# A change to a kernel

A Trainium2 kernel in raw Bass. Each change is traced through the code before it is run; then its result is given, and at the end why.

## The inputs

From the reference program:

~~~python
D_MODEL = 1024
BATCH = 1
SEQ = 256
DEPTH = 2
N_MIXERS = 2
N_MOBA = (DEPTH + 1) // 2
N_GDN = DEPTH // 2
MOBA_HEAD_DIM = 128
MOBA_HEADS = D_MODEL // MOBA_HEAD_DIM
MOBA_WIDTH = MOBA_HEADS * MOBA_HEAD_DIM
MOBA_BLOCK = 256
MOBA_TOP_K = 3
MOBA_Q_CHUNK = 64
MOBA_IN = 4 * MOBA_WIDTH
GDN_HEAD_DIM = 128
GDN_HEADS = D_MODEL // GDN_HEAD_DIM
GDN_WIDTH = GDN_HEADS * GDN_HEAD_DIM
GDN_CONV = 4
GDN_CHUNK = 64
GDN_IN = 4 * GDN_WIDTH + 2 * GDN_HEADS
DEEPNORM_ALPHA = (2.0 * DEPTH) ** 0.25
DEEPNORM_BETA = (8.0 * DEPTH) ** -0.25
LN_EPS = 1e-5
RMS_EPS = 1e-6
L2_EPS = 1e-6
ADA_INIT_SCALE = 0.1
NEG = -1e30
DEPTH_2 = 1
F32 = jnp.float32
EPS = 1e-6
MEM_LEN = 256
GRID_W = 64
CONV_W = 3
ML_HEADS = 4
ML_HEAD_DIM = 128
ML_WIDTH = ML_HEADS * ML_HEAD_DIM
ML_CHUNK = 64
NA_HEADS = 8
NA_HEAD_DIM = 64
NA_WIDTH = NA_HEADS * NA_HEAD_DIM
NA_WIN_ROWS_MAX = 8
NA_WIN_COLS = 16
XA_HEADS = 4
XA_HEAD_DIM = 128
XA_WIDTH = XA_HEADS * XA_HEAD_DIM
N_BRANCHES = 3
D_FF = 2816
def setup_inputs(seed=0):
    out = dict(first_inputs(seed))
    for name, value in second_inputs(seed + 1).items():
        if name != "x":
            out[name + "_2"] = value
    return out
def setup_inputs(seed=0):
    import zlib
    import numpy as np
    out = dict(_drawn_inputs(seed))
    spreads = {}
    factors = {'ln_g': 3.083,
     'gdn_norm_w': 25.836,
     'b_ml_igate_2': 64.0,
     'b_ml_conv_2': 21.582,
     'ml_norm_g_2': 19.131,
     'na_rpb_2': 28.637,
     'mem_norm_g_2': 8.0,
     'b_merge_gate_2': 8.0,
     'b_ffn_conv_2': 20.674,
     'ln_b': 4.091,
     'ffn_norm_g_2': 5.72}
    for name, (base, spread) in spreads.items():
        noise = np.random.default_rng([zlib.crc32(name.encode()), seed]).standard_normal(out[name].shape)
        drawn = base * np.exp(spread * noise) if base else spread * noise
        out[name] = __import__('jax').numpy.asarray(drawn.astype(out[name].dtype))
    for name, factor in factors.items():
        out[name] = (out[name] * factor).astype(out[name].dtype)
    return out
~~~

## The kernel

This version passes the check below. Parts that the changes do not touch are left out, as marked.

~~~python
from contextlib import ExitStack
import numpy as np
import concourse.bass as bass
from concourse import mybir
F32 = mybir.dt.float32
F32R = mybir.dt.float32r
ALU = mybir.AluOpType
ACT = mybir.ActivationFunctionType
X = mybir.AxisListType.X
P = 128
D = 1024
KT = D // P
S = 256
NEG = -1e30
DEPTH = 2
ALPHA = (2.0 * DEPTH) ** 0.25
LN_EPS = 1e-5
EPS = 1e-6
FF = 2816
FT = FF // P
UNIT = 8
GROUP = 4
PAIR = 2
RAW = 4
ADA = 48
LEVELS = 7
STAGES = [("moba_in", 32), ("moba_out", 8), ("gdn_in", 32), ("gdn_out", 8),
          ("mem_kv", 8), ("w_in", 32), ("merge", 24), ("branch", 12), ("w_out", 8), ("ffn_up", 44),
          ("ffn_down", FT)]
FIRST = {}
_n = 0
for _name, _count in STAGES:
    FIRST[_name] = _n
    _n += _count
# ... lines 35 to 43 stand in the diff
COUNT = dict(STAGES)
# ... lines 45 to 52 stand in the diff
          ("merge_b", 24), ("ffn_norm", 8), ("ffn_conv", 66), ("ffn_conv_b", 22),
          ("a_log", 1), ("dt_bias", 1), ("b_ig", 1), ("b_fg", 1)]
PCOL = {}
# ... lines 56 to 62 left out
CCOL = {}
# ... lines 64 to 68 left out
ML_ROWS = 36
def build(nc, io):
    ctx = ExitStack()
    with ctx:
        _program(nc, io, ctx)
def _program(nc, io, ctx):
# ... lines 75 to 81 stand in the diff
        ("_centred", "_scaled", "_x"): [("ln0", KT), ("ln1", KT)],
# ... lines 83 to 90 left out
    for kinds, order in turns.items():
        for kind in kinds:
            at = 0
# ... lines 94 to 97 left out
    def sem(name):
        name = shared.get(name, name)
        if name not in sems:
            sems[name] = ctx.enter_context(nc.semaphore(name))
        return sems[name]
    def after(name, n):
        return sem(name), n + start.get(name, 0)
# ... lines 105 to 107 left out
    in_hi = sb("in_hi", [P, FT, S], F32R)
    in_lo = sb("in_lo", [P, FT, S], F32R)
    x_t = sb("x_t", [P, KT, S])
    proj = sb("proj", [P, 32, S])
# ... lines 112 to 115 left out
    cs = sb("cs", [P, KT])
    mod = sb("mod", [P, 2, 24])
    stat = sb("stat", [P, 2, S])
    ln_bias = sb("ln_bias", [P, 2, KT])
    rows = sb("rows", [ML_ROWS, 6, S])
# ... lines 121 to 123 left out
    small = sb("small", [P, 2, 16])
    work = sb("work", [P, 5 * 1024])
    memkv = sb("memkv", [P, 8, S])
    mem_vnat = sb("mem_vnat", [P, 2, 4 * P])
    ps = ctx.enter_context(nc.psum_tensor("ps", [P, 8, 512], F32))
    def area(at, *shape, of=work):
        v = of[:, at:at + int(np.prod(shape))]
# ... lines 131 to 141 stand in the diff
    fbuf = [area(2048 + 512 * u, 2, S) for u in range(2)]
    eb = [area(2048, 4, S), area(1024, 4, S)]
    ml_vnat = area(0, 2, 4 * P)
    wsum = area(3584, 2, S)
# ... lines 146 to 160 left out
    y_nat = proj[:, 0:KT, :].rearrange("p (t a) b -> p t (a b)", t=2)
# ... lines 162 to 165 left out
    ones = consts[:, CCOL["fw"]:CCOL["fw"] + P]
# ... lines 167 to 169 left out
    def param(name, k=0, n=1, rows_=P):
        return params[0:rows_, PCOL[name] + k:PCOL[name] + k + n]
# ... lines 172 to 174 left out
    def half(bank, k):
        return ps[:, bank, k * S:(k + 1) * S]
    def flat(t):
        return t.rearrange("p a b -> p (a b)")
    loaded, hi_done, lo_done, unit_done, taken = (sem(n) for n in
        ("pair_loaded", "unit_hi", "unit_lo", "unit_multiplied", "bank_taken"))
    def all_taken(name, n=None):
        return GROUP + FIRST[name] + (COUNT[name] if n is None else n)
    block = ctx.enter_context(nc.Block())
    @block.sync
    def _(sp):
        sp.dma_start(params[:], io["params"]).then_inc(sem("params_in"), 16)
        def load(g, src, i=None):
            at = 0 if i is None else i
            if i is not None or g >= RAW:
                sp.wait_ge(lo_done, at * RAW * PAIR + PAIR * (g - RAW + 1))
            sp.dma_start(raw[:, g % RAW, :], src).then_inc(sem(f"slot_in{g % RAW}"), 16)
            if i is not None or g >= 2:
                sp.wait_ge(sem(f"slot_in{(g - 2) % RAW}"), at * 16 + 16 * ((g - 2) // RAW + 1))
                sp.sem_inc(loaded, 1)
# ... lines 195 to 203 left out
        for g in range(2):
            load(g, io["moba_first"][g])
        load(2, io["ada_first"][0])
        sp.dma_start(x_t[:], io["x_t"]).then_inc(sem("x_in"), 16)
        for g in range(3, 10):
# ... lines 209 to 215 stand in the diff
            if start == 0:
                sp.dma_start(consts[:], io["consts"]).then_inc(sem("consts_in"), 16)
# ... lines 218 to 234 stand in the diff
            load_stage(name, head, (pairs - head) // RAW * RAW)
            done = head + (pairs - head) // RAW * RAW
            load_stage(name, done, pairs - done)
        for g in (137, 138):
            sp.wait_ge(sem(f"slot_in{g % RAW}"), 16 * (g // RAW + 1))
            sp.sem_inc(loaded, 1)
# ... lines 241 to 246 left out
    def _(pe):
# ... lines 248 to 300 left out
        def keep_warm(n, bank):
            for _ in range(n):
                pe.matmul(half(bank, 0), ident, consts[:, 0:S], start=True, stop=True)
        def sum_tiles(out, src, ready, name, tiles=KT):
            for k in range(tiles):
                pe.wait_ge(*after(ready, k + 1))
                mm = pe.matmul(out, ones, src[:, k, :], start=(k == 0), stop=(k == tiles - 1))
            mm.then_inc(sem(name), 1)
        def transposes(src, tiles, banks, name, per_bank=2):
# ... lines 310 to 359 left out
        def add_partitions(chunks, name):
            for c in chunks:
                for n in range(KT):
                    mm = pe.matmul(ps[:, 7, c * KT + n:c * KT + n + 1], acc[:, c, n * P:(n + 1) * P], ones[:, 0:1],
                                   start=True, stop=True)
            mm.then_inc(sem(name), 1)
# ... lines 366 to 396 left out
        for p in range(KT):
            ada_products(p)
            if p == 1:
                pe.wait_ge(lo_done, 3)
# ... lines 401 to 404 left out
        pe.wait_ge(lo_done, 4)
        unit(3)
# ... lines 407 to 414 stand in the diff
            for c in range(2):
                mm = pe.transpose(ps[:, bank, c * P:(c + 1) * P], proj[:, 24 + t, c * P:(c + 1) * P], ident)
# ... lines 417 to 432 left out
        high_tile("in1", 7, base=8)
# ... lines 434 to 449 stand in the diff
            mm = pe.matmul(ps[0:40, 6, 0:S], gdn_wg[:, k, :], h_t[:, k, :], start=(k == 0), stop=(k == KT - 1))
        mm.then_inc(sem("gdn_gates"), 1)
        project("gdn_in", None, first_group=1, groups=5)
# ... lines 453 to 471 left out
        for n in range(8):
            u = n % GROUP
            pe.wait_ge(lo_done, LOADED["gdn_in"] + 24 + n + 1)
            pe.wait_ge(taken, FIRST["gdn_in"] + 24 + n + 1)
# ... lines 476 to 483 stand in the diff
        pe.wait_ge(*after("gdn_silu", 6))
        pe.wait_ge(taken, all_taken("gdn_in"))
        for sg in range(2):
# ... lines 487 to 575 left out
            for q, c, p, j, t0, t1 in each():
# ... lines 577 to 580 left out
                if q % 2:
# ... lines 582 to 594 stand in the diff
        first_units("w_in", "in5")
        for k in range(KT):
            mm = pe.matmul(ps[0:64 + ML_ROWS, 6, 0:S], ml_wg[:, k, :], h_t[:, k, :], start=(k == 0), stop=(k == KT - 1))
        mm.then_inc(sem("ml_gates"), 1)
        project("w_in", None, first_group=1, groups=3)
        pe.wait_ge(taken, all_taken("w_in", 16))
# ... lines 601 to 650 left out
        pe.wait_ge(taken, all_taken("w_in", 28))
        transposes(proj[:, 24:28, :], 4, (4, 5), "na_v")
        pe.wait_ge(*after("ml_hsq", 4))
        for h in range(4):
# ... lines 655 to 661 stand in the diff
        attention("na", 8, lambda h: proj[64 * (h % 2):64 * (h % 2) + 64, 16 + h // 2, :],
# ... lines 663 to 665 left out
        pe.wait_ge(taken, all_taken("w_in"))
# ... lines 667 to 682 left out
        def seed(n):
            pe.wait_ge(taken, all_taken("w_out", n + 1))
            for t in range(2):
                pe.matmul(ps[:, 4 + 2 * t + n // 4, (n % 4) * P:(n % 4 + 1) * P], x_t[:, n, t * P:(t + 1) * P], ident,
# ... lines 687 to 696 stand in the diff
        def down(k, t):
# ... lines 698 to 718 left out
    def _(act):
        act_in = [0]
        def link(ins):
            act_in[0] += 1
            ins.then_inc(sem("act_chain"), 1)
            act.wait_ge(*after("act_chain", act_in[0]))
# ... lines 725 to 734 left out
        def high(name, n):
            if FIRST[name] + n >= GROUP:
                act.wait_ge(unit_done, FIRST[name] + n - GROUP + 1)
            high_part(place(name, n), n % GROUP)
# ... lines 739 to 746 left out
        def plain(dst):
            def evac(i, u):
                act.copy(dst[:, bass.ds(i * GROUP + u, 1), :], ps[:, u:u + 1, 0:S]).then_inc(taken, 1)
            return evac
        def split(tag, tiles, src, ready, ready_at, base=0):
            for k in range(tiles):
# ... lines 753 to 770 stand in the diff
        act.wait_ge(*after("params_in", 16))
        act.activation(cs[:], param("c", 0, 8), ACT.Silu).then_inc(sem("cs_ready"), 1)
        act.wait_ge(*after("cs_ready", 1))
        for n in range(GROUP):
            high("moba_in", n)
        for k in range(KT):
            act.wait_ge(sem("ada_rows"), k + 1)
            if k >= 2:
# ... lines 779 to 785 stand in the diff
            act.copy(dst, half(n % GROUP, 0)).then_inc(taken, 1)
# ... lines 787 to 795 left out
        def attention(name, heads, finish, beside=None, round_next=None):
            for h in range(heads + 1):
                if h < heads:
                    act.wait_ge(*after(f"{name}_max", h + 1))
                    for qt in range(2):
                        act.activation(lg[name][h % 2][:, qt, :], lg[name][h % 2][:, qt, :], ACT.Exp,
                                       bias=small[:, 0, 4 * (h % 2) + qt:4 * (h % 2) + qt + 1],
# ... lines 803 to 840 left out
        def moba_finish(h):
            act.wait_ge(*after("moba_out", h + 1))
            act.copy(in_hi[:, 8 + h, :], gated[h % 2]).then_inc(sem("in1_hi"), 1)
# ... lines 844 to 846 left out
        for n in range(KT):
            high("moba_out", n + GROUP)
        squares("ln0", x_t, "ln0_centred")
        root("ln0", LN_EPS)
# ... lines 851 to 857 stand in the diff
                act.copy(in_hi[:, k - 1, :], h_t[:, k - 1, :]).then_inc(sem("in2_hi"), 1)
        def evac_conv(i, u):
            act.wait_ge(*after("conv_free", i * GROUP + (u + 1)))
            act.copy(cin[u][:, 3:3 + S], ps[:, u, 0:S])
            act.activation(proj[:, bass.ds(i * GROUP + u, 1), :], ps[:, u:u + 1, 0:S], ACT.Copy,
                           scale=params[:, bass.ds(i * GROUP + (PCOL["gdn_conv"] + 72 + u), 1)]).then_inc(taken, 1)
        act.wait_ge(*after("ln0_x", KT))
        project("gdn_in", evac_conv, groups=1)
        act.activation(gexp[0:8, 2, 0:1], param("a_log", 0, 1, 8), ACT.Exp).then_inc(sem("gdn_a"), 1)
        act.wait_ge(*after("gdn_gates", 1))
        act.activation(rows[0:8, 3, :], ps[32:40, 6, 0:S], ACT.Sigmoid).then_inc(sem("gdn_rows"), 1)
        act.wait_ge(*after("gdn_z", 1))
        link(act.activation(rows[0:8, 1, :], rows[0:8, 0, :], ACT.Abs))
        link(act.activation(rows[0:8, 1, :], rows[0:8, 1, :], ACT.Exp, scale=-1.0))
        act.activation(rows[0:8, 1, :], rows[0:8, 1, :], ACT.Ln, bias=1.0).then_inc(sem("gdn_ln"), 1)
        project("gdn_in", evac_conv, first_group=1, groups=5)
# ... lines 874 to 888 stand in the diff
        act.copy(gcol[:].rearrange("p a b c -> p (a b c)"), ps[:, 6, 0:32]).then_inc(sem("gdn_col_done"), 1)
        act.wait_ge(*after("gdn_col_done", 1))
        act.activation(gexp[:, 1, :], gcol[:, 0, 1, :], ACT.Exp).then_inc(sem("gdn_e1"), 1)
        for sg in range(2):
# ... lines 893 to 929 left out
            for q in range(2):
# ... lines 931 to 938 stand in the diff
        for n in range(KT):
            high("gdn_out", n + GROUP)
            if n == 3:
                root("mem", EPS)
            if n in (4, 5):
                for k in range(4 * (n - 4), 4 * (n - 3)):
                    act.wait_ge(*after("mem_h", k + 1))
                    act.copy(in_hi[:, 8 + k, :], h_t[:, k, :]).then_inc(sem("in4_hi"), 1)
# ... lines 947 to 991 left out
        for h in range(4):
# ... lines 993 to 999 left out
            act.copy(flat(pt["ml"]), ps[:, 7, :]).then_inc(sem("ml_pt"), 1)
            if h < 3:
                stream("w_in", 22 + 3 * h, proj[:, 22 + 3 * h, :])
            act.wait_ge(*after("ml_pv", h + 1))
# ... lines 1004 to 1011 stand in the diff
            act.wait_ge(*after(f"{name}_pv", h + 1))
            p0 = rows_ * (h % 2) if rows_ == 64 else 0
            t = h // 2 if rows_ == 64 else h
            act.copy(in_hi[p0:p0 + rows_, base + t, :], ps[p0:p0 + rows_, 7, 0:S]).then_inc(sem(f"{name}_high"), 1)
        def gate(n):
            act.wait_ge(unit_done, FIRST["merge"] + n + 1)
            act.activation(proj[:, n, :], half(n % GROUP, 0), ACT.Identity, bias=param("merge_b", n)).then_inc(taken, 1)
# ... lines 1019 to 1025 left out
        act.wait_ge(taken, all_taken("merge"))
        for b in range(3):
            act.activation(proj[:, 8 * b:8 * b + 8, :], proj[:, 8 * b:8 * b + 8, :], ACT.Sigmoid).then_inc(sem("gates"), 1)
        act.wait_ge(taken, all_taken("merge"))
        for n in range(COUNT["branch"]):
            high("branch", n + GROUP)
        split("in7", KT, lambda k: h_t[:, k, :], "merged", lambda k: 9 + k // 2)
        root_table()
        for n in range(KT):
# ... lines 1035 to 1041 stand in the diff
            for m in range(2):
                act.wait_ge(unit_done, i * GROUP + (first + 2 * m + 1))
                act.wait_ge(*after("ffn_pair_free", i * 2 + (2 * base + m + 1)))
                act.copy(cin[m][:, 1:1 + S], ps[:, 2 * m, 0:S]).then_inc(taken, 1)
                act.wait_ge(unit_done, i * GROUP + (first + 2 * m + 2))
                act.copy(fbuf[m][:, 1, :], ps[:, 2 * m + 1, 0:S]).then_inc(taken, 1)
# ... lines 1048 to 1054 left out
                act.activation(fbuf[m][:, 0, :], fbuf[m][:, 0, :], ACT.Gelu_apprx_tanh,
                               bias=params[:, bass.ds(i * 2 + (PCOL["ffn_conv_b"] + 2 * base + m), 1)]
# ... lines 1057 to 1069 left out
        for t in range(2):
            act.wait_ge(sem("down_done"), t + 1)
            for c in range(2):
                if c:
                    act.wait_ge(sem("final_gained"), 2 * t + 1)
# ... lines 1075 to 1085 stand in the diff
        count = [0]
        def link(ins):
            count[0] += 1
            ins.then_inc(sem("dve_chain"), 1)
            dve.wait_ge(*after("dve_chain", count[0]))
        def unit_at(r, i=None, stride=0):
            c = slice((r % PAIR) * UNIT * P, (r % PAIR + 1) * UNIT * P)
            if i is None:
                return raw[:, (r // PAIR) % RAW, c]
            slot = (i * (stride // PAIR) + r // PAIR) % RAW
            return raw[:, bass.ds(slot, 1), c].rearrange("p a b -> p (a b)")
        def low_part(src, u):
            dve.tensor_tensor(w_lo[:, u, :], src, w_hi[:, u, :].bitcast(F32), ALU.subtract).then_inc(lo_done, 1)
        def low(name, n):
            dve.wait_ge(hi_done, FIRST[name] + n + 1)
            low_part(unit_at(place(name, n)), n % GROUP)
# ... lines 1102 to 1104 left out
        def project(name, before=None, first_group=0, groups=None):
# ... lines 1106 to 1111 left out
        def split(tag, tiles, src, base=0):
# ... lines 1113 to 1116 left out
        def h_tile(k):
            return h_t[:, k, :]
# ... lines 1119 to 1132 left out
        def modulation(at, chunks, column, one_plus=None):
            link(dve.tensor_tensor(flat_mod[:, KT * at:KT * (at + chunks)], ps[:, 7, column:column + KT * chunks],
                                   param("ada_b", KT * at, KT * chunks), ALU.add))
            if one_plus is not None:
                scale = flat_mod[:, one_plus * KT:one_plus * KT + KT]
                link(dve.tensor_scalar(scale, scale, 1.0, None, ALU.add))
        pair_of = lambda v: v.rearrange("p (a b) -> p a b", a=2)
        for k in range(KT):
            dve.wait_ge(sem("ada_columns"), k + 1)
            dve.tensor_tensor(pair_of(mod[:, 0, 0:2 * KT])[:, :, k:k + 1], pair_of(ps[:, 6 + k % 2, 0:2]),
                              pair_of(param("ada_b", 0, 2 * KT))[:, :, k:k + 1], ALU.add).then_inc(sem("mod_tile"), 1)
            dve.wait_ge(sem("mod_tile"), k + 1)
# ... lines 1145 to 1156 stand in the diff
                r = MIXED + 2 * u + 1
                dve.wait_ge(loaded, i * (8 // PAIR) + (r // PAIR + 1))
                dve.wait_ge(lo_done, i * 8 + r)
# ... lines 1160 to 1171 stand in the diff
                    dve.wait_ge(*after(f"{name}_scores", h + 1))
# ... lines 1173 to 1180 left out
                if h < heads:
# ... lines 1182 to 1184 left out
                    for qt in range(2):
                        ins = dve.tensor_scalar(lg[name][h % 2][:, qt, :], lg[name][h % 2][:, qt, :], a[:, qt:qt + 1], None, ALU.mult)
# ... lines 1187 to 1197 left out
        def moba_logits(h):
            for qt in range(2):
                ins = dve.scalar_tensor_tensor(lg["moba"][h % 2][:, qt, :], half(4 + h % 2, qt), float(P) ** -0.5,
                                               strip("neg", qt), ALU.mult, ALU.add)
            ins.then_inc(sem("moba_logits"), 1)
        def moba_finish(h):
# ... lines 1204 to 1206 left out
            dve.tensor_tensor(gated[h % 2], half(7, 0), proj[:, 16 + h, :], ALU.mult).then_inc(sem("moba_out"), 1)
            dve.wait_ge(*after("in1_hi", h + 1))
            dve.tensor_tensor(in_lo[:, 8 + h, :], gated[h % 2], in_hi[:, 8 + h, :].bitcast(F32), ALU.subtract
                              ).then_inc(sem("in1_lo"), 1)
# ... lines 1211 to 1227 stand in the diff
            y = half(n % GROUP, 0)
            dve.wait_ge(unit_done, FIRST[name] + (n if unit is None else unit) + 1)
            if gate is None:
                dve.tensor_tensor(x_t[:, n, :], x_t[:, n, :], y, ALU.add).then_inc(taken, 1)
            else:
                dve.scalar_tensor_tensor(x_t[:, n, :], y, gate, x_t[:, n, :], ALU.mult, ALU.add).then_inc(taken, 1)
        def centre(tag):
            dve.wait_ge(*after(f"{tag}_sum", 1))
            for k in range(KT):
                dve.scalar_tensor_tensor(x_t[:, k, :], half(4, 0), -1.0 / D, x_t[:, k, :], ALU.mult, ALU.add
# ... lines 1238 to 1244 stand in the diff
        def low_input(tag, k, src, base=0):
# ... lines 1246 to 1270 stand in the diff
            dve.memset(cin[m][:, 0:3], 0.0).then_inc(sem("edges"), 1)
        def conv(i, u):
            first = FIRST["gdn_in"]
            dve.wait_ge(taken, i * GROUP + (GROUP + first + u + 1))
            tile = proj[:, bass.ds(i * GROUP + u, 1), :]
            for n, tap in enumerate((2, 1, 0)):
                if n:
                    dve.wait_ge(*after("conv_tap", i * 8 + (2 * u + n)))
                ins = dve.scalar_tensor_tensor(tile, cin[u][:, tap:tap + S].rearrange("p (a b) -> p a b", a=1),
# ... lines 1280 to 1291 left out
        for c in range(2):
            ins = dve.tensor_tensor_scan(rows[0:8, 2, c * P:(c + 1) * P], rows[0:8, 4, c * P:(c + 1) * P],
                                         rows[0:8, 0, c * P:(c + 1) * P], 0.0, ALU.add, ALU.add)
        ins.then_inc(sem("gdn_rows"), 1)
        project("gdn_in", conv, first_group=1, groups=5)
        def unit_length(t):
            two = proj[:, 2 * t:2 * t + 2, :]
            dve.wait_ge(*after("gdn_unit_bc", t + 1))
# ... lines 1300 to 1316 stand in the diff
        dve.tensor_tensor(gexp[:, 1, :], gexp[:, 1, :], gcol[:, 1, 1, :], ALU.mult).then_inc(sem("gdn_e1"), 1)
        dve.wait_ge(*after("gdn_unit", 8))
        one = ident.rearrange("p (a b) -> p a b", a=1).to_broadcast([P, 4, P])
        for sg in range(2):
            for p in range(2):
# ... lines 1322 to 1327 left out
                for m in range(2):
# ... lines 1329 to 1332 left out
                    for c in range(2):
                        ins = dve.tensor_scalar(dec[:, 2 * m + c, :], ps[:, m, c * P:(c + 1) * P],
# ... lines 1335 to 1346 left out
            for lv in range(LEVELS):
                for p in range(2):
                    n = (sg * LEVELS + lv) * 2 + p
                    t, tt = tri(8, 2 * sg + p), tri(16, 2 * sg + p)
                    if lv == 0:
                        dve.wait_ge(*after("gdn_p", n + 1))
                        dve.tensor_tensor(t, one, ps[:, 6 + p, :].rearrange("p (a b) -> p a b", a=4), ALU.subtract)
                        dve.tensor_tensor(tt, one, ctm[p], ALU.subtract).then_inc(sem("gdn_t"), 1)
# ... lines 1355 to 1359 left out
                    dve.tensor_tensor(tt, tt, ps[:, 2 * p + 1, :].rearrange("p (a b) -> p a b", a=4), ALU.subtract
                                      ).then_inc(sem("gdn_t"), 1)
            dve.wait_ge(*after("gdn_s1", sg + 1))
# ... lines 1363 to 1368 stand in the diff
                dve.wait_ge(*after("gdn_osq", t + 1))
                src = two
            else:
                dve.wait_ge(*after("gdn_osq", t + 1))
# ... lines 1373 to 1380 stand in the diff
                two = proj[:, 2 * t:2 * t + 2, :]
# ... lines 1382 to 1461 left out
        for h in range(4):
# ... lines 1463 to 1473 left out
            for d in range(2):
                r = h + 32 * d
                ins = dve.tensor_tensor(den[:, 2 * d:2 * d + 2].rearrange("p (a b) -> p a b", b=1),
# ... lines 1477 to 1482 left out
            for qt in range(2):
                ins = dve.tensor_scalar(wsum[:, qt, :], e[:, qt, :], den[:, qt:qt + 1], None, ALU.mult)
            link(ins)
            for qt in range(2):
                dve.scalar_tensor_tensor(wsum[:, qt, :], e[:, 2 + qt, :], den[:, 2 + qt:3 + qt], wsum[:, qt, :],
                                         ALU.mult, ALU.add).then_inc(sem("ml_w"), 1)
            for n in range(3 if h < 3 else 2):
                low("w_in", 20 + 3 * h + n + GROUP)
            dve.wait_ge(*after("ml_o", 1))
# ... lines 1492 to 1499 stand in the diff
            dve.wait_ge(*after("ml_rms_bc", t + 1))
# ... lines 1501 to 1504 left out
        def na_logits(h):
            dve.wait_ge(*after("na_bias", h + 1))
            dve.scalar_tensor_tensor(flat(lg["na"][h % 2]), ps[:, 4 + h % 2, :], 64.0 ** -0.5, flat(bias[h % 2]),
                                     ALU.mult, ALU.add).then_inc(sem("na_logits"), 1)
# ... lines 1509 to 1584 left out
        for t in range(2):
# ... lines 1586 to 1589 left out
            dve.tensor_tensor(y_nat[:, t, 0:512], ps[:, 4 + 2 * t, :], gain[:, 0:512], ALU.mult
                              ).then_inc(sem("final_gained"), 1)
# ... lines 1592 to 1612 stand in the diff
                else:
                    pool.wait_ge(*after(f"{tag}_total", k - 1))
                    ins = pool.tensor_tensor(stat[:, 0, :], stat[:, 0, :], src[:, k, :], ALU.add)
                ins.then_inc(sem(f"{tag}_total"), 1)
# ... lines 1617 to 1619 left out
        for sg in range(2):
            for p in range(2):
                g = 2 * sg + p
                for m in range(2):
                    pool.wait_ge(*after("gdn_qe", 2 * g + m + 1))
                    ins = pool.tensor_tensor(qg[:, 2 * p + m, :], qg[:, 2 * p + m, :], proj[:, 2 * g + m, P:S], ALU.mult)
# ... lines 1626 to 1680 left out
    return np.ascontiguousarray(np.hstack([out[n] for n, _ in CONSTS]).astype(np.float32))
# ... lines 1682 to 1687 left out
def _paired(units):
    return np.ascontiguousarray(units.reshape(-1, PAIR, P, UNIT * P).transpose(0, 2, 1, 3).reshape(-1, P, PAIR * UNIT * P))
# ... lines 1690 to 1701 left out
def kernel(**inputs):
# ... lines 1703 to 1709 left out
    moba_in = _rows_of(_by_output(np.concatenate([moba[:, :2048], moba[:, 3072:], moba[:, 2048:3072]], 1)))
# ... lines 1711 to 1720 stand in the diff
    a["mem_kv"] = _pairs(_by_output(t["w_mem_kv_2"][0]))
    a["w_in"] = _pairs(_by_output(np.concatenate([w_in[:, :2048], w_in[:, 2064:4112]], 1)))
# ... lines 1723 to 1731 left out
    a["x_t"] = _tiles(t["x"][0])
# ... lines 1733 to 1759 left out
    io = {n: nc.dram_tensor(f"in_{n}", v.shape, F32, kind="ExternalInput").ap() for n, v in a.items()}
# ... lines 1761 to 1765 left out
~~~

## The check

Each version is built for the chip and then run in the instruction-level simulator with its race detector on. The run must end, and the outputs must be finite and agree with the reference within bounds. A version can fail by a data race, a semaphore race, a deadlock, NaN or inf, wrong values, a read of memory that it has not written, or a refusal by the build. The simulator fills memory that was never written with NaN and refuses most reads of bytes that still belong to an earlier tile.

## Change 1, to the kernel above

~~~diff
--- before.py
+++ after.py
@@ -35,9 +35,9 @@
 UNITS = _n
 ADA_FIRST = GROUP
 MIXED = ADA_FIRST + 16
-OUT_FIRST = MIXED + 2 * (32 - GROUP)
-ADA_LAST = OUT_FIRST + GROUP
-LOADED = {n: 16 + f + 32 for n, f in FIRST.items()}
+PLAIN = MIXED + 2 * 24
+ADA_LATE = PLAIN + GROUP + 40
+LOADED = {n: f + (40 if n in ("moba_out", "gdn_in") else 48) for n, f in FIRST.items()}
 LOADED["moba_in"] = MIXED - 2 * GROUP
 STRIDE = {n: 8 if n == "moba_in" else 4 for n in FIRST}
 STEP = {n: 2 if n == "moba_in" else 1 for n in FIRST}
@@ -45,8 +45,8 @@
 def place(name, n):
     if name == "moba_in" and n < GROUP:
         return n
-    if name == "moba_out" and n < GROUP:
-        return OUT_FIRST + n
+    if name == "moba_in" and n >= 28:
+        return PLAIN + n - 28
     return LOADED[name] + STRIDE[name] * (n // GROUP) + STEP[name] * (n % GROUP)
 PARAMS = [("c", 8), ("ada_b", 48), ("ln_g", 16), ("ln_b", 16), ("gdn_conv", 96), ("gdn_norm", 1),
           ("ml_conv", 24), ("ml_conv_b", 8), ("ml_norm", 4), ("mix_norm", 8), ("mem_norm", 8),
@@ -75,7 +75,7 @@
     def sb(name, shape, dt=F32):
         return ctx.enter_context(nc.sbuf_tensor(name, shape, dt))
     turns = {
-        ("_total",): [(n, KT - 1) for n in ("ln0", "ln1", "ffn")],
+        ("_total",): [(n, KT - 2) for n in ("ln0", "ln1", "ffn")],
         ("_sum",): [("ln0", 1), ("ln1", 1)],
         ("_root", "_sumsq"): [("ln0", 1), ("mem", 1), ("ln1", 1), ("mix", 1), ("ffn", 1)],
         ("_sq",): [(n, KT) for n in ("ln0", "mem", "ln1", "mix", "ffn")],
@@ -131,11 +131,14 @@
         return v.rearrange("p (a b) -> p a b", a=shape[0]) if len(shape) == 2 else v
     acc = area(0, 4, D)
     sq = area(0, KT, S)
+    first_h = proj[:, 24:32, :]
+    sq_of = {"ln0": proj[:, 24:32, :], "mem": sq, "ln1": sq, "mix": sq, "ffn": sq}
     h_t = area(2048, KT, S)
     vnat = area(0, 2, D)
     lg = {n: [area(2048, 2, S), area(2560, 2, S)] for n in ("na", "xa")}
     pt = {n: area(3072, 2, S) for n in ("ml", "na", "xa")}
     bias = [area(4096, 2, S), area(4608, 2, S)]
+    acc_late = area(0, D, of=memkv[:].rearrange("p a b -> p (a b)"))
     ada_rows = [area(4096 + S * n, S) for n in range(2)]
     cs_wide = area(4608, KT, 32)
     cin = [area((S + 3) * u, S + 3) for u in range(GROUP)]
@@ -209,7 +212,7 @@
             load(g, io["ada_first"][g - 2])
         load(10, io["mixed"][0])
         load(11, io["mixed"][1])
-        for start, stop in ((0, 3), (3, 6)):
+        for start, stop in ((0, 3), (3, 5)):
             with sp.Fori(start, stop) as i:
                 for c in range(RAW):
                     load(12 + c, io["mixed"][bass.ds(i * RAW + (2 + c), 1)].rearrange("a p n -> (a p) n"), i)
@@ -218,17 +221,16 @@
                 sp.dma_start(gdn_wg[:], io["gdn_wg"]).then_inc(sem("gate_w_in"), 16)
                 sp.dma_start(ml_wg[:], io["ml_wg"]).then_inc(sem("gate_w_in"), 16)
         for c in range(2):
-            load(36 + c, io["mixed"][26 + c])
+            load(32 + c, io["mixed"][22 + c])
         for c in range(2):
-            load(38 + c, io["moba_out"][c])
-        for c in range(2):
-            load(40 + c, io["ada_last"][c])
-        for c in range(2):
-            load(42 + c, io["moba_out"][2 + c])
-        for name, units in STAGES[2:]:
+            load(34 + c, io["moba_last"][c])
+        for name, units in STAGES[1:]:
             if name == "ffn_up":
                 sp.wait_ge(*after("na_logits", 8))
                 sp.dma_start(gain, io["final_gain"]).then_inc(sem("gain_in"), 16)
+            if name == "gdn_out":
+                for c in range(4):
+                    load(ADA_LATE // PAIR + c, io["ada_late"][c])
             pairs = units // PAIR
             head = -(LOADED[name] // PAIR) % RAW if pairs > 2 * RAW else 0
             load_stage(name, 0, head)
@@ -407,8 +409,8 @@
         project("moba_in", None, first_group=1, groups=5)
         stream("moba_in", 24)
         pe.wait_ge(*after("consts_in", 16))
-        pe.wait_ge(lo_done, MIXED + 32)
-        add_partitions(range(0, 2), "mod_gate")
+        pe.wait_ge(lo_done, MIXED + 16)
+        add_partitions(range(0, 1), "mod_gate")
         pe.wait_ge(*after("mod_read", 1))
         def turn_v(t, bank):
             pe.wait_ge(taken, all_taken("moba_in", 25 + t))
@@ -434,16 +436,17 @@
         low_tiles("in1", base=8)
         pe.wait_ge(*after("moba_out", 8))
         project_short("moba_out", None, base=8, first=4)
-        def sum_total(bank, tag, name):
-            pe.wait_ge(*after(f"{tag}_total", KT - 1))
-            pe.matmul(half(bank, 0), ones, stat[:, 0, :], start=True, stop=True).then_inc(sem(name), 1)
+        def sum_total(out, tag, last, ready, name):
+            pe.wait_ge(*after(f"{tag}_total", KT - 2))
+            pe.matmul(out, ones, stat[:, 0, :], start=True, stop=False)
+            pe.wait_ge(*ready)
+            pe.matmul(out, ones, last, start=False, stop=True).then_inc(sem(name), 1)
         def sum_squares(tag):
-            sum_tiles(half(5, 0), sq, f"{tag}_sq", f"{tag}_sumsq")
-        sum_total(4, "ln0", "ln0_sum")
-        pe.wait_ge(lo_done, ADA_LAST + GROUP)
-        add_partitions(range(2, 4), "mod_rest")
+            sum_tiles(half(5, 0), sq_of[tag], f"{tag}_sq", f"{tag}_sumsq")
+        sum_total(half(4, 0), "ln0", x_t[:, KT - 1, :], (taken, all_taken("moba_out")), "ln0_sum")
+        add_partitions(range(1, 2), "mod_rest")
         sum_squares("ln0")
-        keep_warm(8, 6)
+        add_partitions(range(2, 3), "mod_rest")
         first_units("gdn_in", "in2")
         pe.wait_ge(*after("gate_w_in", 32))
         for k in range(KT):
@@ -476,8 +479,12 @@
             unit(u)
             if 2 <= n <= 5:
                 length_sums(n - 2)
-        keep_warm(10, 4)
-        pe.wait_ge(*after("gdn_len", 2))
+        pe.wait_ge(lo_done, ADA_LATE + KT)
+        for n in range(KT):
+            mm = pe.matmul(ps[:, 5, n:n + 1], acc_late[:, n * P:(n + 1) * P], ones[:, 0:1], start=True, stop=True)
+        mm.then_inc(sem("mod_last"), 1)
+        pe.wait_ge(*after("mod_read", 2))
+        pe.wait_ge(*after("gdn_len", 1))
         pe.wait_ge(taken, all_taken("gdn_in"))
         spread(rows[0:16, 5, :], range(16), 16, (4, 5, 7, 3), "gdn_unit")
         pe.wait_ge(*after("gdn_unit", 8))
@@ -582,13 +589,13 @@
                     mm.then_inc(sem("gdn_ot"), 1)
         out_sums(1)
         keep_warm(5, 1)
-        pe.wait_ge(*after("gdn_rms", 2))
+        pe.wait_ge(*after("gdn_rms", 1))
         spread(rows[0:8, 5, :], range(8), 8, (4, 5, 6, 7), "gdn_gated")
         first_units("gdn_out", "in3")
         sum_squares("mem")
         project_short("gdn_out", None, first=4)
         keep_warm(3, 6)
-        sum_total(4, "ln1", "ln1_sum")
+        sum_total(half(4, 0), "ln1", x_t[:, KT - 1, :], (taken, all_taken("gdn_out")), "ln1_sum")
         project_short("mem_kv", "in4", base=8, between={1: lambda: sum_squares("ln1"), 4: lambda: sum_squares("mix")})
         pe.wait_ge(taken, all_taken("mem_kv"))
         transposes(memkv[:, 4:8, :], 4, (4, 5), "mem_v")
@@ -655,7 +662,8 @@
             mm = pe.matmul(ps[0:4, 6, 0:S], pick(h, 4), gsq[:, h, :], start=(h == 0), stop=(h == 3))
         mm.then_inc(sem("ml_hsum"), 1)
         stream("w_in", 31)
-        pe.wait_ge(*after("ml_root", 2))
+        pe.wait_ge(*after("ml_root", 1))
+        pe.wait_ge(*after("ml_h", 4))
         pe.wait_ge(*after("na_v_natural", 2))
         spread(rows[0:4, 0, :], range(4), 4, (6, 7), "ml_rms")
         pe.wait_ge(*after("ml_rms", 2))
@@ -687,10 +695,9 @@
                           start=(n % 4 == 0), stop=False)
         for n in range(KT - 1):
             seed(n)
-        pe.wait_ge(*after("ffn_total", KT - 1))
-        pe.matmul(half(3, 1), ones, stat[:, 0, :], start=True, stop=True).then_inc(sem("ffn_sumsq"), 1)
+        sum_total(half(0, 1), "ffn", sq[:, KT - 1, :], after("ffn_sq", KT), "ffn_sumsq")
         seed(KT - 1)
-        keep_warm(7, 2)
+        keep_warm(3, 2)
         first_units("ffn_up", "in8")
         project("ffn_up", None, first_group=1, groups=10)
         first = FIRST["ffn_down"]
@@ -753,18 +760,20 @@
                 act.wait_ge(*after(ready, ready_at(k)))
                 act.copy(in_hi[:, base + k, :], src(k)).then_inc(sem(f"{tag}_hi"), 1)
         def square(tag, src, k):
-            act.activation(sq[:, k, :], src[:, k, :], ACT.Square).then_inc(sem(f"{tag}_sq"), 1)
+            act.activation(sq_of[tag][:, k, :], src[:, k, :], ACT.Square).then_inc(sem(f"{tag}_sq"), 1)
         def squares(tag, src, ready=None):
             for k in range(KT):
                 if ready:
                     act.wait_ge(*after(ready, k + 1))
                 square(tag, src, k)
         def root_table():
-            link(act.activation(small[:, 1, 13:14], eps_col(EPS), ACT.Sqrt))
+            link(act.activation(small[:, 1, 13:14], eps_col(EPS), ACT.Ln))
+        def inverse_root(out, total, eps, mean, done):
+            link(act.activation(out, total, ACT.Ln, bias=eps, scale=mean))
+            act.activation(out, out, ACT.Exp, scale=-0.5).then_inc(sem(done), 1)
         def root(tag, eps, at=(5, 0)):
             act.wait_ge(*after(f"{tag}_sumsq", 1))
-            act.activation(stat[:, 1, :], half(*at), ACT.Sqrt, bias=eps_col(eps), scale=1.0 / D
-                           ).then_inc(sem(f"{tag}_root"), 1)
+            inverse_root(stat[:, 1, :], half(*at), eps_col(eps), 1.0 / D, f"{tag}_root")
         def eps_col(eps):
             return small[:, 1, 15:16] if eps == LN_EPS else small[:, 1, 14:15]
         act.sem_inc(taken, GROUP)
@@ -779,7 +788,8 @@
                 act.wait_ge(sem("ada_columns"), k - 1)
             act.copy(ada_rows[k % 2], half(4 + k % 2, 0)).then_inc(sem("ada_copied"), 1)
             act.wait_ge(*after("h0", k + 1))
-            act.copy(in_hi[:, k, :], h_t[:, k, :]).then_inc(sem("in0_hi"), 1)
+            act.copy(in_hi[:, k, :], first_h[:, k, :]).then_inc(sem("in0_hi"), 1)
+            act.activation(x_t[:, k, :], x_t[:, k, :], ACT.Copy, scale=ALPHA).then_inc(sem("x_alpha"), 1)
         project("moba_in", plain(proj), groups=6)
         def copy_out(name, n, dst):
             act.wait_ge(unit_done, FIRST[name] + n + 1)
@@ -851,7 +861,7 @@
         for k in range(KT + 1):
             if k < KT:
                 act.wait_ge(*after("ln0_scaled", k + 1))
-                act.activation(h_t[:, k, :], sq[:, k, :], ACT.Identity, bias=ln_bias[:, 0, k:k + 1],
+                act.activation(h_t[:, k, :], sq_of["ln0"][:, k, :], ACT.Identity, bias=ln_bias[:, 0, k:k + 1],
                                scale=mod[:, 1, 8 + k:9 + k]).then_inc(sem("h1"), 1)
             if k >= 1:
                 act.wait_ge(*after("h1", k))
@@ -874,15 +884,17 @@
         for n in range(8):
             act.wait_ge(unit_done, FIRST["gdn_in"] + 24 + n + 1)
             act.copy(proj[:, 24 + n, :], half(n % GROUP, 0)).then_inc(taken, 1)
-            high("gdn_in", 24 + n + GROUP)
+            if n < GROUP:
+                high("gdn_in", 28 + n)
+            else:
+                high("gdn_out", n - GROUP)
             if n < 6:
                 act.wait_ge(*after("conv_free", GROUP + 4 * (n + 1)))
                 act.activation(proj[:, 4 * n:4 * n + 4, :], proj[:, 4 * n:4 * n + 4, :], ACT.Silu
                                ).then_inc(sem("gdn_silu"), 1)
             if n == 6:
                 act.wait_ge(*after("gdn_sum", 4))
-                act.activation(rows[0:16, 5, :], ps[0:16, 7, 0:S], ACT.Sqrt, bias=small[0:16, 1, 14:15]
-                               ).then_inc(sem("gdn_len"), 1)
+                inverse_root(rows[0:16, 5, :], ps[0:16, 7, 0:S], small[0:16, 1, 14:15], 1.0, "gdn_len")
         act.wait_ge(taken, all_taken("gdn_in"))
         act.activation(proj[:, 24:32, :], proj[:, 24:32, :], ACT.Silu).then_inc(sem("gdn_silu"), 1)
         act.wait_ge(*after("gdn_cols", 1))
@@ -931,8 +943,7 @@
                 act.wait_ge(*after("gdn_ot", 2 * sg + q + 1))
                 act.copy(flat(proj[:, 4 * sg + 2 * q:4 * sg + 2 * q + 2, :]), ps[:, 2 + q, :]).then_inc(sem("gdn_o"), 1)
         act.wait_ge(*after("gdn_osum", 2))
-        act.activation(rows[0:8, 5, :], ps[0:8, 0, 0:S], ACT.Sqrt, bias=small[0:8, 1, 14:15], scale=1.0 / P
-                       ).then_inc(sem("gdn_rms"), 1)
+        inverse_root(rows[0:8, 5, :], ps[0:8, 0, 0:S], small[0:8, 1, 14:15], 1.0 / P, "gdn_rms")
         split("in3", KT, lambda k: proj[:, k, :], "gdn_gated", lambda k: k // 2 + 1)
         act.wait_ge(*after("mem_in", 16))
         squares("mem", proj[:, 8:16, :])
@@ -1004,8 +1015,7 @@
             act.activation(gsq[:, h, :], half(7, 0), ACT.Square).then_inc(sem("ml_hsq"), 1)
         natural("na_v", 4, (4, 5), vnat)
         act.wait_ge(*after("ml_hsum", 1))
-        act.activation(rows[0:4, 0, :], ps[0:4, 6, 0:S], ACT.Sqrt, bias=small[0:4, 1, 14:15], scale=1.0 / P
-                       ).then_inc(sem("ml_root"), 1)
+        inverse_root(rows[0:4, 0, :], ps[0:4, 6, 0:S], small[0:4, 1, 14:15], 1.0 / P, "ml_root")
         stream("w_in", 31, proj[:, 31, :])
         split("in6m", 4, lambda k: proj[:, k, :], "ml_rms", lambda k: k // 2 + 1, base=8)
         def high_of(name, base, h, rows_):
@@ -1035,7 +1045,7 @@
             high("w_out", n + GROUP)
             act.wait_ge(taken, all_taken("w_out", n + 1))
             square("ffn", x_t, n)
-        root("ffn", EPS, (3, 1))
+        root("ffn", EPS, (0, 1))
         split("in8", KT, lambda k: h_t[:, k, :], "ffn_h", lambda k: k + 1)
         def ffn(i, base):
             first = FIRST["ffn_up"] + GROUP * base
@@ -1075,11 +1085,11 @@
                 act.activation(dump[:, c * 512:(c + 1) * 512], ps[:, 4 + 2 * t + c, :], ACT.Square,
                                accum_out=small[:, 0, 4 * t + c:4 * t + c + 1]).then_inc(sem("final_sq"), 1)
             act.wait_ge(sem("final_sum"), t + 1)
-            act.activation(small[:, 0, 4 * t + 2:4 * t + 3], small[:, 0, 4 * t + 2:4 * t + 3], ACT.Sqrt,
-                           bias=eps_col(EPS), scale=1.0 / D).then_inc(sem("final_root"), 1)
+            inverse_root(small[:, 0, 4 * t + 2:4 * t + 3], small[:, 0, 4 * t + 2:4 * t + 3], eps_col(EPS), 1.0 / D,
+                         "final_scale")
             act.wait_ge(sem("final_scale"), t + 1)
             act.wait_ge(sem("final_gained"), 2 * t + 2)
-            act.activation(y_nat[:, t, 0:512], y_nat[:, t, 0:512], ACT.Copy, scale=small[:, 0, 4 * t + 3:4 * t + 4]
+            act.activation(y_nat[:, t, 0:512], y_nat[:, t, 0:512], ACT.Copy, scale=small[:, 0, 4 * t + 2:4 * t + 3]
                            ).then_inc(sem("final_left"), 1)
     @block.vector
     def _(dve):
@@ -1145,12 +1155,12 @@
             dve.sem_inc(lo_done, PAIR)
             if k == 0:
                 dve.wait_ge(*after("x_in", 16))
-            dve.tensor_scalar(h_t[:, k, :], x_t[:, k, :], mod[:, 0, 8 + k:9 + k], mod[:, 0, k:k + 1], ALU.mult, ALU.add
+            dve.tensor_scalar(first_h[:, k, :], x_t[:, k, :], mod[:, 0, 8 + k:9 + k], mod[:, 0, k:k + 1], ALU.mult, ALU.add
                               ).then_inc(sem("h0"), 1)
             dve.wait_ge(*after("in0_hi", k + 1))
-            dve.tensor_tensor(in_lo[:, k, :], h_tile(k), in_hi[:, k, :].bitcast(F32), ALU.subtract
+            dve.tensor_tensor(in_lo[:, k, :], first_h[:, k, :], in_hi[:, k, :].bitcast(F32), ALU.subtract
                               ).then_inc(sem("in0_lo"), 1)
-        dve.wait_ge(*after("acc_zero", 2))
+        dve.wait_ge(*after("acc_zero", 1))
         with dve.Fori(0, 6) as i:
             for u in range(GROUP):
                 low_in_loop("moba_in", i, u)
@@ -1160,12 +1170,6 @@
                 a = acc[:, bass.ds(i // 2, 1), :].rearrange("p a b -> p (a b)")
                 dve.scalar_tensor_tensor(a, unit_at(r, i, 8), cs[:, bass.ds((i % 2) * GROUP + u, 1)], a,
                                          ALU.mult, ALU.add).then_inc(lo_done, 1)
-        def add_modulation(n):
-            r = MIXED + 2 * n + 1 if n < 28 else ADA_LAST + n - 28
-            dve.wait_ge(loaded, r // PAIR + 1)
-            dve.wait_ge(lo_done, r)
-            dve.scalar_tensor_tensor(acc[:, n // KT, :], unit_at(r), cs[:, n % KT:n % KT + 1], acc[:, n // KT, :],
-                                     ALU.mult, ALU.add).then_inc(lo_done, 1)
         def attention(name, heads, logits, finish, beside=None):
             for h in range(heads + 1):
                 if h < heads:
@@ -1211,17 +1215,12 @@
         dve.wait_ge(*after("moba_z", 1))
         dve.wait_ge(*after("mod_gate", 1))
         modulation(2, 1, 0)
-        modulation(5, 1, KT)
         dve.sem_inc(sem("mod_read"), 1)
         def beside_moba(n):
             if n in (0, 1, 3, 5):
                 low("moba_in", {0: 28, 1: 29, 3: 30, 5: 31}[n])
-            if n in (0, 2, 4, 6):
-                add_modulation(24 + n // 2)
             if n in (7, 8, 9, 10):
                 low("moba_out", n - 7)
-            if n in (11, 12, 13, 14):
-                add_modulation(17 + n)
         dve.wait_ge(*after("consts_in", 16))
         attention("moba", 8, moba_logits, moba_finish, beside=beside_moba)
         def residual(name, n, gate=None, unit=None):
@@ -1238,7 +1237,6 @@
                                          ).then_inc(sem(f"{tag}_centred"), 1)
         def invert(tag):
             dve.wait_ge(*after(f"{tag}_root", 1))
-            link(dve.reciprocal(stat[:, 1, :], stat[:, 1, :]))
         def scaled(src, dst, gain, k, done):
             dve.scalar_tensor_tensor(dst[:, k, :], src[:, k, :], param(gain[0], gain[1] + k),
                                      stat[:, 1, :], ALU.mult, ALU.mult).then_inc(sem(done), 1)
@@ -1246,25 +1244,25 @@
             dve.wait_ge(*after(f"{tag}_hi", k + 1))
             dve.tensor_tensor(in_lo[:, base + k, :], src, in_hi[:, base + k, :].bitcast(F32), ALU.subtract
                               ).then_inc(sem(f"{tag}_lo"), 1)
-        dve.wait_ge(*after("x_alpha", 1))
+        dve.wait_ge(*after("x_alpha", KT))
         for n in range(KT):
             residual("moba_out", n, mod[:, 0, 16 + n:17 + n])
             low("moba_out", n + GROUP)
         centre("ln0")
-        dve.wait_ge(*after("mod_rest", 1))
-        modulation(3, 2, 2 * KT, one_plus=4)
+        dve.wait_ge(*after("mod_rest", 2))
+        modulation(3, 2, KT, one_plus=4)
         link(dve.tensor_tensor(ln_bias[:, 0, :], param("ln_b", 0, KT), mod[:, 1, 8:16], ALU.mult))
         link(dve.tensor_tensor(ln_bias[:, 0, :], ln_bias[:, 0, :], mod[:, 1, 0:8], ALU.add))
         link(dve.tensor_scalar(ln_bias[:, 1, :], param("ln_b", 0, KT), ALPHA, None, ALU.mult))
         invert("ln0")
         for k in range(KT + 2):
             if k < KT:
-                scaled(x_t, sq, ("ln_g", 0), k, "ln0_scaled")
+                scaled(x_t, sq_of["ln0"], ("ln_g", 0), k, "ln0_scaled")
             if k >= 2:
                 low_input("in2", k - 2, h_tile(k - 2))
         dve.wait_ge(*after("ln0_scaled", KT))
         for k in range(KT):
-            dve.tensor_scalar(x_t[:, k, :], sq[:, k, :], ALPHA, ln_bias[:, 1, k:k + 1], ALU.mult, ALU.add
+            dve.tensor_scalar(x_t[:, k, :], sq_of["ln0"][:, k, :], ALPHA, ln_bias[:, 1, k:k + 1], ALU.mult, ALU.add
                               ).then_inc(sem("ln0_x"), 1)
         dve.wait_ge(*after("ln0_x", KT))
         for m in range(GROUP):
@@ -1300,17 +1298,30 @@
             dve.scalar_tensor_tensor(two, two, float(P) ** -0.5 if t < 4 else 1.0,
                                      ps[:, (4, 5, 7, 3)[t % 4], :].rearrange("p (a b) -> p a b", a=2),
                                      ALU.mult, ALU.mult).then_inc(sem("gdn_unit"), 1)
+        def late_gate(k):
+            r = ADA_LATE + k
+            dve.wait_ge(loaded, r // PAIR + 1)
+            dve.wait_ge(lo_done, r)
+            if k == 0:
+                ins = dve.tensor_scalar(acc_late, unit_at(r), cs[:, 0:1], None, ALU.mult)
+            else:
+                ins = dve.scalar_tensor_tensor(acc_late, unit_at(r), cs[:, k:k + 1], acc_late, ALU.mult, ALU.add)
+            ins.then_inc(lo_done, 1)
         for n in range(8):
-            low("gdn_in", 24 + n + GROUP)
+            if n < GROUP:
+                low("gdn_in", 28 + n)
+            else:
+                late_gate(2 * n - 8)
+                late_gate(2 * n - 7)
             if n < 4:
                 dve.wait_ge(*after("gdn_silu", n + 1))
                 if n == 3:
                     dve.wait_ge(*after("gdn_sum", 1))
                 dve.tensor_tensor(lsq[:, 4 * n % 12:4 * n % 12 + 4, :], proj[:, 4 * n:4 * n + 4, :],
                                   proj[:, 4 * n:4 * n + 4, :], ALU.mult).then_inc(sem("gdn_sq"), 1)
-            if n == 6:
-                dve.wait_ge(*after("gdn_len", 1))
-                dve.reciprocal(rows[0:16, 5, :], rows[0:16, 5, :]).then_inc(sem("gdn_len"), 1)
+        dve.wait_ge(*after("mod_last", 1))
+        link(dve.tensor_tensor(mod[:, 1, 2 * KT:3 * KT], ps[:, 5, 0:KT], param("ada_b", 5 * KT, KT), ALU.add))
+        dve.sem_inc(sem("mod_read"), 1)
         for t in range(8):
             unit_length(t)
         dve.wait_ge(*after("gdn_e1", 1))
@@ -1363,6 +1374,8 @@
             dve.tensor_copy(flat(s1), ps[:, 5, :]).then_inc(sem("gdn_s1s"), 1)
             dve.wait_ge(*after("gdn_v1", sg + 1))
             dve.tensor_copy(flat(v1), ps[:, 4, :]).then_inc(sem("gdn_v1s"), 1)
+        for n in range(GROUP):
+            low("gdn_out", n)
         for t in range(4):
             two = proj[:, 2 * t:2 * t + 2, :]
             if t < 2:
@@ -1373,8 +1386,6 @@
                 src = ps[:, t, :].rearrange("p (a b) -> p a b", a=2)
             dve.scalar_tensor_tensor(two, src, param("gdn_norm"), proj[:, 24 + 2 * t:26 + 2 * t, :],
                                      ALU.mult, ALU.mult).then_inc(sem("gdn_weighted"), 1)
-        dve.wait_ge(*after("gdn_rms", 1))
-        dve.reciprocal(rows[0:8, 5, :], rows[0:8, 5, :]).then_inc(sem("gdn_rms"), 1)
         dve.wait_ge(*after("gdn_weighted", 4))
         for t in range(KT // 2 + 1):
             if t < KT // 2:
@@ -1492,8 +1503,6 @@
             dve.wait_ge(*after("ml_hsq", h + 1))
             dve.scalar_tensor_tensor(proj[:, h, :], half(7, 0), param("ml_norm", h), proj[:, 12 + h, :],
                                      ALU.mult, ALU.mult).then_inc(sem("ml_h"), 1)
-        dve.wait_ge(*after("ml_root", 1))
-        dve.reciprocal(rows[0:4, 0, :], rows[0:4, 0, :]).then_inc(sem("ml_root"), 1)
         dve.wait_ge(*after("ml_h", 4))
         for t in range(2):
             two = proj[:, 2 * t:2 * t + 2, :]
@@ -1592,21 +1601,15 @@
             dve.wait_ge(sem("final_sq"), 2 * t + 2)
             a = small[:, 0, 4 * t:4 * t + 4]
             dve.tensor_tensor(a[:, 2:3], a[:, 0:1], a[:, 1:2], ALU.add).then_inc(sem("final_sum"), 1)
-            dve.wait_ge(sem("final_root"), t + 1)
-            dve.reciprocal(a[:, 3:4], a[:, 2:3]).then_inc(sem("final_scale"), 1)
             dve.wait_ge(sem("final_scale"), t + 1)
             dve.wait_ge(sem("final_gained"), 2 * t + 2)
-            dve.tensor_scalar(y_nat[:, t, 512:D], y_nat[:, t, 512:D], a[:, 3:4], None, ALU.mult
+            dve.tensor_scalar(y_nat[:, t, 512:D], y_nat[:, t, 512:D], a[:, 2:3], None, ALU.mult
                               ).then_inc(sem("final_right"), 1)
     @block.gpsimd
     def _(pool):
-        pool.memset(acc[:, 0:2, :], 0.0).then_inc(sem("acc_zero"), 1)
-        pool.wait_ge(*after("in0_lo", KT))
-        pool.memset(acc[:, 2:4, :], 0.0).then_inc(sem("acc_zero"), 1)
-        pool.wait_ge(*after("h0", KT))
-        pool.tensor_scalar(x_t[:], x_t[:], ALPHA, None, ALU.mult).then_inc(sem("x_alpha"), 1)
+        pool.memset(acc[:, 0:3, :], 0.0).then_inc(sem("acc_zero"), 1)
         def total(tag, src, ready):
-            for k in range(1, KT):
+            for k in range(1, KT - 1):
                 pool.wait_ge(*ready(k))
                 if k == 1:
                     ins = pool.tensor_tensor(stat[:, 0, :], src[:, 0, :], src[:, 1, :], ALU.add)
@@ -1711,10 +1714,11 @@
     moba_out = _rows_of(_by_output(t["moba_w_out"][0]))
     ada = t["ada_w"].reshape(2, KT, P, 3, KT, P)
     a["ada_first"] = np.ascontiguousarray(ada[0, :, :, 0:2].transpose(3, 1, 0, 2, 4).reshape(KT, P, PAIR * D))
-    rest = np.concatenate([ada[b, :, :, c].reshape(KT, P, D) for b, c in ((0, 2), (1, 2), (1, 0), (1, 1))])
+    rest = np.concatenate([ada[b, :, :, c].reshape(KT, P, D) for b, c in ((0, 2), (1, 0), (1, 1), (1, 2))])
     a["moba_first"] = _paired(moba_in[:GROUP])
-    a["mixed"] = _paired(np.stack([moba_in[GROUP:], rest[:28]], 1).reshape(56, P, D))
-    a["ada_last"] = _paired(rest[28:])
+    a["mixed"] = _paired(np.stack([moba_in[GROUP:28], rest[:24]], 1).reshape(48, P, D))
+    a["moba_last"] = _paired(moba_in[28:])
+    a["ada_late"] = _paired(rest[24:])
     a["moba_out"] = _paired(moba_out)
     a["gdn_in"] = _pairs(_by_output(gdn[:, :4096]))
     a["gdn_out"] = _pairs(_by_output(t["gdn_w_out"][0]))
~~~

### Trace

1. Hunks in order.
- Constants: PLAIN = 68, ADA_LATE = 112. LOADED is moba_out 72, gdn_in 80, gdn_out 120. `place` sends moba_in 28..31 to 68..71.
- `turns`: `_total` falls to 6 increments.
- `first_h` and ln0's squares are aliased to proj[24:32]; `acc_late` is memkv's first 1024 columns.
- Sync: the mixed loop ends at 5, then moba_last, moba_out and ada_late loads follow.
- PE: mod_gate covers chunk 0, mod_rest covers chunks 1 and 2 after moba_out, and mod_last goes to bank 5. `sum_total` gets a second matmul, and ffn's sum goes to half(0,1).
- ACT: Ln then Exp replaces Sqrt; ALPHA scaling moves here; gdn high order is rewritten.
- DVE: reciprocals and `add_modulation` are removed, `late_gate` is added.
- Pool: one memset of acc[0:3], shorter totals. Host: arrays are regrouped.

2. Do raw indices and loads agree? FIRST gives moba_out 32, gdn_in 40, gdn_out 72. Pairs 10 and 11 take mixed 0,1. The loops i=0..4 take pairs 12..31 from mixed 2..21, and pairs 32,33 take 22,23. Pairs 34,35 take moba_last, 36..39 moba_out, 40..55 gdn_in, 56..59 ada_late, and 60 on gdn_out. The total is 230+48 = 278 units, 139 pairs, which matches the closing `(137, 138)`. The host supplies 24+24 = 48 mixed units. Indices agree.

3. Are accumulations right? r = 20+8i+2u+1 and acc index i//2. At i=0,u=0, r=21 into chunk 0 with cs 0. At i=3,u=3, r=51 into chunk 1 with cs 7. At i=5,u=3, r=67 into chunk 2. `rest` is ordered (0,2),(1,0),(1,1),(1,2), so chunks 1 and 2 are modulation 3 and 4. Their columns are 8..23 of bank 7, read by `modulation(3, 2, KT, one_plus=4)` after mod_rest 2. Chunk 0 is complete at lo_done 36 = MIXED+16. The arithmetic holds.

4. Can the late gate deadlock? `load(g)` waits lo_done 2(g-3) and publishes pair g-2. ACT at n=4 needs pair 60, so load 62 must issue, needing lo_done 118. DVE reaches 118 after late_gate k=5 in its trip n=6. Before that it waits for the high parts of gdn_in 28..31 and gdn_silu up to 4 (given by ACT by n=3), gdn_sum 1, and pairs up to 58, whose load 60 needs 114. For k=6,7 pair 59 needs load 61, at 116. ACT's n=6 needs pair 61, load 63, at 120, given by k=7. PE then sees lo_done 120. No cycle. The moba part is similar: raw 72 needs load 38 at 70, after `low` of 28 and 29; raw 76 needs load 40 at 74.

5. Do bank 5 and acc_late behave? k=0 writes acc_late before any read. PE sends eight columns to bank 5, DVE reads them after mod_last, and PE waits mod_read 2 before `spread` writes bank 5. Chunk 5 takes ada_b at 5*KT. Whether memkv has another alias in this phase is not printed.

6. The totals: Pool trips are k=1..6, giving six increments, and PE adds tile 7 itself after `taken` or ffn_sq 8. For ffn, bank 0 is written after seed 6 has waited w_out tile 6 taken, so bank 0's evacuation (tile 4) is over; tile 7 sits in bank 3. The first ffn_up unit in bank 0 waits for in8, which follows the root. The start flag clears bank 0's written bits only, and no group is open there. No fault.

7. The roots: exp(-0.5 ln(mean·x + eps)) is the inverse root, `link` orders the in-place pair, and each done semaphore rises once. gdn_len, gdn_rms and ml_root waits fell to 1; PE adds a wait on ml_h 4 to replace the order lost with the reciprocal. final_scale rises once per t, from ACT, and both users read column 2. These agree.

8. x_alpha: DVE reads x_t tile k for h0, ACT waits h0 k+1 before scaling it, and DVE waits x_alpha 8 before the residual. first_h in proj[24:32] is written before the projection's tiles 24..31, and groups=6 reaches only tiles 0..23. That is ordered.

9. Who else writes the columns where acc chunks 1 and 2 now wait? `acc = area(0, 4, D)`: chunk 1 is work columns 1024..2047, chunk 2 is 2048..3071. In the passing code chunks 0 and 1 were both summed by `add_partitions(range(0, 2), "mod_gate")` before `def turn_v`; only 2048..4095 had to live through the attention. Now chunk 1 is first read by `add_partitions(range(1, 2), "mod_rest")`, after moba_out. The squares were moved away from area(0), but `vnat = area(0, 2, D)` remains, columns 0..2047. Its size is two token tiles by 1024, precisely moba's eight heads of V; the na use, `natural("na_v", 4, (4, 5), vnat)`, fills only 512 of each row, and ml and mem have arrays of their own.

10. `turn_v` transposes proj[24+t] for both c, after PE has waited mod_read 1. The ACT destination of those eight tiles is in left-out lines, so it is not proved by a printed line. With vnat as destination, vnat[:,1,:] is exactly columns 1024..2047, all of chunk 1. That write follows mod_read, hence follows DVE's loop, and PE's later sum follows the attention, so no race arises. The sum would then be of V for tokens 128..255 rather than the cs-weighted ada rows.

11. Consequence: modulation chunk 3, the shift of layer 1, becomes finite nonsense. It enters ln_bias[:,0,:] and h1, so every gdn input is off. Chunk 2 is above vnat and survives: h_t's h1 writes there wait for ln0_scaled, which comes after mod_rest 2.

12. Weighing: index, deadlock and semaphore checks close. The one clobber is ordered and finite, resting on vnat being moba's V store, which its shape strongly suggests. The forecast is wrong values from the layer-1 shift; if V were kept elsewhere, the version would probably pass.

Verdict before the run: it gives wrong values (chance of passing: 36 in 100).

### Result

The version passed the check. It also gave the right result on a Trainium2 chip.

## Why change 1 passed

A near version failed with a data race:

~~~text
PsumBankConflict: PSUM bank conflict (core 0): PE WRITE(ps) and the earlier DVE READ(ps) both use PSUM bank 7, partitions 0-31, and nothing orders them: the earlier instruction is DVE instruction #696 and engine PE is only synchronized with DVE instructions through #693.
[cut]
~~~

From that version to this one:

~~~diff
--- before.py
+++ after.py
@@ -664,4 +664,5 @@
         stream("w_in", 31)
         pe.wait_ge(*after("ml_root", 1))
+        pe.wait_ge(*after("ml_h", 4))
         pe.wait_ge(*after("na_v_natural", 2))
         spread(rows[0:4, 0, :], range(4), 4, (6, 7), "ml_rms")
@@ -695,5 +696,5 @@
         for n in range(KT - 1):
             seed(n)
-        sum_total(half(3, 1), "ffn", sq[:, KT - 1, :], after("ffn_sq", KT), "ffn_sumsq")
+        sum_total(half(0, 1), "ffn", sq[:, KT - 1, :], after("ffn_sq", KT), "ffn_sumsq")
         seed(KT - 1)
         keep_warm(3, 2)
@@ -1045,5 +1046,5 @@
             act.wait_ge(taken, all_taken("w_out", n + 1))
             square("ffn", x_t, n)
-        root("ffn", EPS, (3, 1))
+        root("ffn", EPS, (0, 1))
         split("in8", KT, lambda k: h_t[:, k, :], "ffn_h", lambda k: k + 1)
         def ffn(i, base):
~~~

The easiest place to break is the end of the ml branch. For each head DVE reads bank 7 in `dve.scalar_tensor_tensor(proj[:, h, :], half(7, 0), ...)` and raises `ml_h`. PE then writes banks 6 and 7 in `spread(rows[0:4, 0, :], range(4), 4, (6, 7), "ml_rms")`.

Before the change, PE waited for `ml_root` 2. The second increment came from DVE's reciprocal, which stood after those reads in DVE's queue, so it ordered them too. The change deletes the reciprocal, and `inverse_root(..., "ml_root")` on ACT raises the semaphore once. That says nothing about DVE's last read of bank 7.

The near version lacked `pe.wait_ge(*after("ml_h", 4))`. Its message names a PE write and an earlier DVE read, #696, on bank 7, with PE synchronized only through #693. The read is likely the last head's gating. The added wait covers all four heads, and it is the only differing line that orders anything on bank 7. The other difference moves the ffn sum from bank 3 to bank 0, so it cannot remove this message. By the code it closes a second gap: the first matmul of `sum_total` waits only for `ffn_total` 6, while DVE may still read tile 7 of w_out from bank 3. No message shown reports that one.

The rule is in the message and the Trainium skill's PSUM page: two engines on one bank and quadrant must be ordered, whatever the columns. That page has PE's write against DVE's access raise a hardware error. The near version on a chip is not run.

Elsewhere, the pair indices, the late gate's `lo_done` counts and the single-increment waits agree, as trace steps 2, 4 and 7 found.

The trace in hindsight. The forecast was wrong. Steps 9 to 11 failed, and step 12 built its verdict on them: from the shape of `vnat = area(0, 2, D)` they took moba's V to be stored there and to overwrite acc chunk 1. No printed line writes moba's V to `vnat`. The one printed use is `natural("na_v", 4, (4, 5), vnat)`, where the destination is an argument, so the name and size decide nothing. Step 10 itself said the store was not proved, yet step 11 spoke of a consequence as fact. The printed `lg` for "na" and "xa" in `work` omits "moba", a hint that moba's scratch is kept elsewhere while `acc` is live. The correct chunk 1 in the passing run speaks against the clobber.

Step 7 closed the real risk, with the right reason, but never named bank 7, its reader `half(7, 0)` or its writer `spread`. Step 12 gave that risk no weight. The counts in steps 2, 3 and 4 recount correctly.

To carry over. When an instruction is removed whose semaphore increment also ordered earlier reads on its queue, list every PSUM bank those reads touch and find the wait that now covers them. Do not infer a buffer's writer from its shape.
